# Transformer block with bidirectional gated linear attention, latent attention and feed-forward

A Trainium2 kernel in Tile, and a series of changes to it. Each change is traced through the code, then its result is given.

The kernel runs one block over 512 tokens of width 1024, with most large products formed from high and low parts by three matmuls (`mm3`). The first three of the four gated linear attention heads pass through a software-pipelined loop: while head h goes through `turned`, `queries`, `scores`, `values`, `states` and `out`, the decays of head h+1 are built by `sums` and `exps` from a `Gates` set, and further projections are started and finished in between. SBUF tiles come from shared tags such as `u2` (29 slots) and `u4` (26 slots), weights pass through `wf`, `wh` and `wl`, and PSUM is divided into four `mm` and four `at` banks. Tile derives the semaphores from the tile accesses, and extra edges through `issued_after` hold chosen instructions in program order.

## The inputs

The reference program's inputs, by name, type and shape:

~~~text
x: float32 [1, 512, 1024]
positions: int32 [1, 512]
g_mix: float32 [1, 1024]
w_in: float32 [1, 1024, 5824]
w_gate_f: float32 [1, 16, 512]
b_gate_f: float32 [1, 512]
w_gate_b: float32 [1, 16, 512]
b_gate_b: float32 [1, 512]
g_gla: float32 [1, 1024]
g_q: float32 [1, 384]
w_uq: float32 [1, 384, 768]
g_kv: float32 [1, 256]
w_ukv: float32 [1, 256, 1536]
w_out: float32 [1, 1024, 1024]
g_mlp: float32 [1, 1024]
w_ff1: float32 [1, 1024, 4096]
w_ff2: float32 [1, 4096, 1024]
g_final: float32 [1024]
~~~

## The kernel

This version passes the check below. Parts that the changes do not touch are left out, as marked.

~~~python
from contextlib import ExitStack
import numpy as np
import concourse.bacc as bacc
import concourse.bass as bass
import concourse.tile as tile
from concourse import bass_utils, mybir
from concourse._compat import with_exitstack
from concourse.masks import make_identity
F32 = mybir.dt.float32
F32R = mybir.dt.float32r
I32 = mybir.dt.int32
AF = mybir.ActivationFunctionType
ALU = mybir.AluOpType
AX = mybir.AxisListType
P = 128
S = 512
NT = S // P
D = 1024
KD = D // P
DFF = 4096
EPS = 1e-6
GH, GDV = 4, 256
MH, NOPE, ROPE, MV = 8, 64, 32, 128
HALF = ROPE // 2
QK_SCALE = float((NOPE + ROPE) ** -0.5)
GQ_SCALE = float(P ** -0.5)
INV_NORM = 1.0 / 16.0
C_GQ, C_GK, C_GV, C_GR = 0, 512, 1024, 2048
C_ZG = 3072
C_CQ, C_CKV, C_KR = 3104, 3488, 3744
C_ZA, C_ZB = 3776, 4800
TWO_PI_A = 6.28125
TWO_PI_B = 1.93500518798828125e-3
TWO_PI_C = 3.0199159819567e-7
INV_TWO_PI = float(1.0 / (2.0 * np.pi))
ROUND_MAGIC = 12582912.0
K_INV, K_SIGN = 0, 1
def shape_constants():
    c = np.zeros((P, 2), np.float32)
    p = np.arange(P)
    inv = np.power(np.float32(10000.0), -(np.arange(HALF, dtype=np.float32) / np.float32(HALF)))
    c[:, K_INV] = inv[p % HALF]
    c[:, K_SIGN] = np.where(p % ROPE < HALF, -1.0, 1.0)
    return c
@with_exitstack
def tile_block(ctx: ExitStack, tc: tile.TileContext, t, out: bass.AP):
    nc = tc.nc
    sb = ctx.enter_context(tc.tile_pool(name="sb", bufs=1))
    pp = ctx.enter_context(tc.tile_pool(name="pp", bufs=4, space=bass.MemoryType.PSUM))
    serial = [0]
    def tl(shape, dt, tag, bufs, name):
        serial[0] += 1
        return sb.tile(shape, dt, tag=tag, bufs=bufs, name=f"{name}_{serial[0]}")
    def u2(name, dt=F32, shape=(P, S)):
        return tl(list(shape), dt, "u2", 29, name)
    def u4(name, dt=F32R, shape=(P, 2, S)):
        return tl(list(shape), dt, "u4", 26, name)
    def sm(name, n=4, dt=F32):
        return tl([P, n], dt, "sm", 24, name)
    def ps(tag, name):
        serial[0] += 1
        return pp.tile([P, S], F32, tag=tag, bufs=4, name=f"{name}_{serial[0]}")
    def one(shape, dt, name):
        return sb.tile(shape, dt, tag=name, bufs=1, name=name)
    def raw(x):
        return x.bitcast(F32)
    def mm3(acc, lh, ll, rh, rl, start, stop, onto=False):
        nc.tensor.matmul(acc, lh, rh, start=start, stop=False, skip_group_check=onto)
        nc.tensor.matmul(acc, lh, rl, start=False, stop=False, skip_group_check=onto)
        nc.tensor.matmul(acc, ll, rh, start=False, stop=stop, skip_group_check=onto)
    def split(hi, lo, src, rest=nc.vector):
        nc.scalar.activation(hi, src, AF.Copy)
        rest.tensor_tensor(lo, src, raw(hi), op=ALU.subtract)
    def split_scaled(hi, lo, src, scale):
        nc.scalar.activation(hi, src, AF.Copy, scale=scale)
        nc.vector.scalar_tensor_tensor(lo, src, scale, raw(hi), op0=ALU.mult, op1=ALU.subtract)
    def issued_after(ins, before):
        tc.add_manual_dep(
            ins, before,
            mybir.DependencyInfo(mybir.DependencyClass.NoSync, mybir.DependencyReason.DATA),
            reason="program order",
        )
    def traced():
        return len(nc.cur_bb.bb.instructions)
# ... lines 85 to 93 left out
    SP_ONLY = (mybir.EngineType.SP,)
    PE_ONLY = (mybir.EngineType.PE,)
    SPLITTERS = (mybir.EngineType.Activation, mybir.EngineType.DVE)
    def goes_behind(late, early, engines):
        ins = nc.cur_bb.bb.instructions
        for e in engines:
            a, b = [[i for i in ins[x:y] if i.engine == e] for x, y in (early, late)]
            if a and b:
                issued_after(b[0], a[-1].name)
    V_GLA, V_Q, V_KV, V_MLP, V_BF, V_BB, V_MIX, V_CST = 0, 8, 11, 13, 21, 25, 29, 37
# ... lines 104 to 124 left out
    def load_gates():
        for d, name in (("f", "w_gate_f"), ("b", "w_gate_b")):
# ... lines 127 to 132 left out
            gates[d] = u2(f"gate_{d}", F32R)
    def square_half(rows, c, parts, junk, first):
        n = 0 if first else 1
        nc.scalar.activation(
            junk[:, c * S : (c + 1) * S], rows[:, c * S : (c + 1) * S], AF.Square, accum_out=parts[:, n : n + 1]
        )
        if first:
            nc.gpsimd.tensor_scalar(parts[:, 2:3], parts[:, 0:1], 1.0 / D, EPS, op0=ALU.mult, op1=ALU.add)
    def row_rstd(parts):
        nc.vector.scalar_tensor_tensor(
            parts[:, 3:4], parts[:, 1:2], 1.0 / D, parts[:, 2:3], op0=ALU.mult, op1=ALU.add
        )
        nc.gpsimd.tensor_tensor(parts[:, 3:4], parts[:, 3:4], mhalf, op=ALU.pow)
        return parts[:, 3:4]
    class Flipped:
        def __init__(self, gains, name):
            self.gains, self.name = gains, name
            self.out = [u4(f"{name}T{k}") for k in range(KD)]
            self.banks = {}
# ... lines 152 to 160 left out
        def evacuate(self, half, ks=range(KD)):
            tok = slice(half * 256, half * 256 + 256)
            for k in ks:
                hl = self.out[k]
                src = self.banks[half][k % 4][:, (k // 4) * 256 : (k // 4) * 256 + 256]
                split_scaled(hl[:, 0, tok], hl[:, 1, tok], src, self.gains[:, k : k + 1])
    def stage(nk, nw, name):
        wf = tl([P, nk, nw], F32, "wf", 3, f"{name}f")
        return wf
    def halves(nk, nw, name):
        wh = tl([P, nk, nw], F32R, "wh", 4, f"{name}h")
        wl = tl([P, nk, nw], F32R, "wl", 4, f"{name}l")
        return wh, wl
# ... lines 174 to 182 left out
    def proj_begin(w, col, name, tag="mm"):
        wh, wl = weights(w[:, col : col + P], name)
        return wh, wl, ps(tag, name)
    def begin_late(col, name, tag="mm", w=None):
        wf = stage(KD, P, name)
        nc.sync.dma_start(wf, (w_in if w is None else w)[:, col : col + P].rearrange("(k p) w -> p k w", p=P))
        wh, wl = halves(KD, P, name)
        nc.scalar.activation(wh, wf, AF.Copy)
        def lows():
            nc.vector.tensor_tensor(wl, wf, raw(wh), op=ALU.subtract)
        return (wh, wl, ps(tag, name)), lows
    def proj_run(begun, src, half=None, ks=range(KD)):
        wh, wl, acc = begun
        c = slice(0, S) if half is None else slice(half * 256, half * 256 + 256)
        for k in ks:
            mm3(acc[:, c], wh[:, k, :], wl[:, k, :], src[k][:, 0, c], src[k][:, 1, c], k == 0, k == KD - 1)
        return acc
    def proj_T(col, name, tag="mm"):
        return proj_run(proj_begin(w_in, col, name, tag), xT)
    r_x, r_x2 = one([P, NT], F32, "r_x"), one([P, NT], F32, "r_x2")
    R = one([P, S], F32, "R")
    def feature_rstd(sq, n, name, scaled=False):
        return rstd_diag(feature_sums(sq, name), n, name, scaled)
    def feature_sums(sq, name, tag="at"):
        tot = ps(tag, f"{name}ss")
        for j in range(NT):
            nc.tensor.matmul(tot[:, j : j + 1], sq[:, j * P : (j + 1) * P], ones[:, 0:1], start=True, stop=True)
        return tot
# ... lines 211 to 232 left out
    def spread(diag, name, tag="at"):
        rs = ps(tag, f"{name}rs")
        for x in range(2):
            nc.tensor.matmul(
                rs, ones_r, diag[:, x].rearrange("p a b -> p (a b)"), start=x == 0, stop=x == 1
            )
        return rs
# ... lines 240 to 262 left out
    def add_square(k, before):
        q = u2(f"sq{k}")
        nc.scalar.activation(q, xraw[k], AF.Square)
        if before is not None:
            nc.vector.tensor_tensor(q, q, before, op=ALU.add)
        return q
# ... lines 269 to 296 left out
    def gated(acc, name):
        z = u2(f"z{name}")
        nc.vector.tensor_tensor(z, acc, R, op=ALU.mult)
        th = u2(f"t{name}")
        nc.scalar.activation(th, z, AF.Tanh, scale=0.5)
        return z, th
    def qk_normed(h, x, acc):
        n = u2(f"{'gq' if x == 0 else 'gk'}n{h}")
        if x == 0:
            nc.vector.scalar_tensor_tensor(n, acc, GQ_SCALE, R, op0=ALU.mult, op1=ALU.mult)
        else:
            nc.vector.tensor_tensor(n, acc, R, op=ALU.mult)
        return n
    zb_early = [begun for begun, _ in zb_early]
    qk = {(0, x): qk_normed(0, x, f_accs[x]) for x in range(2)}
    g2 = [gated(f_accs[2 + x], f"b{x}")[1] for x in range(2)]
# ... lines 313 to 317 left out
    def split_gates():
        for d in ("f", "b"):
            nc.scalar.activation(gates[d], wg_raw[d], AF.Copy)
            nc.vector.tensor_tensor(
                gates[d][64:128, :], wg_raw[d][64:128, :], raw(gates[d][64:128, :]), op=ALU.subtract
            )
    def z_chunk_begin(tag):
# ... lines 325 to 330 left out
        return w, ps(tag, "zk")
    def z_chunk_run(begun):
        w, acc = begun
        for k in range(KD):
            for x in range(2):
                nc.tensor.matmul(
                    acc, w[:, k, :], xT[k][:, x, :], start=k == 0 and x == 0, stop=k == KD - 1 and x == 1
                )
        return acc
    def z_chunk_finish(acc):
        both = u2("zkl")
        nc.scalar.activation(both[0:64, :], acc[64:128, :], AF.Copy)
        nc.vector.tensor_tensor(both[0:64, :], acc[0:64, :], both[0:64, :], op=ALU.add)
        nc.vector.tensor_tensor(kr[0:64, :], both[0:64, :], R[0:64, :], op=ALU.mult)
        nc.scalar.activation(z4[0:32, :], kr[0:32, :], AF.Copy)
        nc.vector.tensor_tensor(z4[32:64, :], kr[0:32, :], raw(z4[0:32, :]), op=ALU.subtract)
        nc.vector.tensor_copy(z4[64:128, :], raw(z4[0:64, :]))
        for a, b in ((32, 48), (48, 32)):
            nc.sync.dma_start(kswap[a + 32 : a + 48, :], kr[b : b + HALF, :])
            nc.sync.dma_start(kr[a + 32 : a + 48, :], kr[a : a + HALF, :])
    class Gates:
        def __init__(self, h):
            self.l = u4("l", F32)
            self.ms = []
            for i, d in enumerate(("f", "b")):
                bcol = (V_BF if d == "f" else V_BB) + h
                bias = gvec[:, bcol : bcol + 1]
                acc = ps("mm", f"gate{d}")
                nc.tensor.matmul(acc, gates[d][:, h * P : (h + 1) * P], z4, start=True, stop=True)
                nc.scalar.activation(self.l[:, i], acc, AF.Abs, bias=bias)
                m = u2(f"m{d}")
                nc.vector.tensor_scalar(m, acc, bias, 0.0, op0=ALU.add, op1=ALU.min)
                self.ms.append(m)
            nc.scalar.activation(self.l, self.l, AF.Exp, scale=-1.0)
            self.parts, self.rr, self.dif = {}, {}, {}
        def logs(self):
            nc.scalar.activation(self.l, self.l, AF.Ln, bias=1.0)
        def sums(self, d):
            i = 0 if d == "f" else 1
            rr = tl([P, NT, P + 1], F32, "rr", 2, f"rr{d}")
            nc.gpsimd.memset(rr[:, :, 0:1], 0.0)
            for j in range(NT):
                c = slice(j * P, (j + 1) * P)
                nc.vector.tensor_tensor_scan(
                    rr[:, j, 1:], self.ms[i][:, c], self.l[:, i, c], 0.0, ALU.add, ALU.subtract
                )
            dif = u2(f"dif{d}", F32, (P, NT, P))
            off = 1 if d == "f" else 0
            nc.vector.tensor_tensor(
                dif, rr[:, :, off : off + P], rr[:, :, 64:65].to_broadcast([P, NT, P]), op=ALU.subtract
            )
            self.rr[d], self.dif[d] = rr, dif
        def exps(self, d):
            sign = 1.0 if d == "f" else -1.0
            rr, dif = self.rr[d], self.dif[d]
            ee = u4(f"ee{d}", F32, (P, 2, NT, P))
            nc.scalar.activation(ee[:, 0], dif, AF.Exp, scale=sign * INV_NORM)
            nc.scalar.activation(ee[:, 1], dif, AF.Exp, scale=-sign * INV_NORM)
            v3 = tl([P, 3, NT], F32, "v3", 4, f"v3{d}")
            nc.gpsimd.tensor_copy(v3[:, 0, :], rr[:, :, 64])
            nc.gpsimd.tensor_tensor(v3[:, 1, :], rr[:, :, P], rr[:, :, 64], op=ALU.subtract)
            nc.gpsimd.tensor_copy(v3[:, 2, :], rr[:, :, P])
            e3 = tl([P, 3, NT], F32, "e3", 4, f"e3{d}")
            nc.scalar.activation(e3, v3, AF.Exp, scale=INV_NORM)
            self.parts[d] = ee, e3
    FWD, BWD = (0, 1, 2), (3, 2, 1)
    def gla_near(h, parts):
        near = {d: u4(f"qk{d}", F32, (P, 2, NT, P)) for d in ("f", "b")}
        for x in (1, 0):
            n = qk.pop((h, x))
            for d in ("f", "b"):
                nc.vector.tensor_tensor(
                    near[d][:, x].rearrange("p a b -> p (a b)"), n,
                    parts[d][0][:, x].rearrange("p a b -> p (a b)"), op=ALU.mult,
                )
        return near
    def decays(d, e3):
        fq, fk = (e3[:, 0], e3[:, 1]) if d == "f" else (e3[:, 1], e3[:, 0])
        return fq, fk, e3[:, 2]
    def gla_coefs(parts):
        coefs = {}
        for d, src in (("f", FWD), ("b", BWD)):
            fq, fk, eT = decays(d, parts[d][1])
            c = tl([P, 2], F32, "c3", 4, f"c3{d}")
            first, second = src[0], src[1]
            nc.gpsimd.tensor_tensor(
                c[:, 0:1], fq[:, second : second + 1], fk[:, first : first + 1], op=ALU.mult
            )
            nc.gpsimd.tensor_tensor(
                c[:, 1:2], eT[:, second : second + 1], fk[:, first : first + 1], op=ALU.mult
            )
            coefs[d] = c
        return coefs
    C3 = 3 * P
    class Linear:
        def __init__(self, h, parts, near):
            self.h, self.parts, self.near = h, parts, near
            self.half, self.at = h // 2, (h % 2) * GDV
            self.cols = slice(self.at, self.at + GDV)
        def turned(self):
            self.kt = {}
            for d, src in (("f", FWD), ("b", BWD)):
                bank = ps("at", f"kt{d}")
                for n, j in enumerate(src):
                    nc.tensor.transpose(bank[:, n * P : (n + 1) * P], self.near[d][:, 1, j], ident)
                hl = u4(f"kt{d}")
                split(hl[:, 0, 0:C3], hl[:, 1, 0:C3], bank[:, 0:C3])
                self.kt[d] = hl
        def queries(self):
            self.q = {}
            for d, to in (("f", slice(1, 4)), ("b", slice(0, 3))):
                hl = u4(f"qs{d}")
                src = self.near[d][:, 0, to].rearrange("p a b -> p (a b)")
                split(hl[:, 0, 0:C3], hl[:, 1, 0:C3], src, nc.gpsimd)
                self.q[d] = hl
        def scores(self):
            banks = {}
            for d in ("b", "f"):
                banks[d] = ps("at", f"sc{d}")
                for j in range(NT):
                    nc.tensor.matmul(
                        banks[d][:, j * P : (j + 1) * P], self.near[d][:, 1, j], self.near[d][:, 0, j],
                        start=True, stop=True,
                    )
            bds = u2("bds")
            nc.scalar.activation(bds, banks["b"], AF.Copy)
            for j in range(NT):
                dj = slice(j * P, (j + 1) * P)
                nc.vector.copy_predicated(banks["f"][:, dj], after.bitcast(I32), bds[:, dj])
            hl = u4("sc")
            split(hl[:, 0, :], hl[:, 1, :], banks["f"])
            self.sc = hl
        def values(self):
            banks = [ps("at", f"kv{n}") for n in range(3)]
            self.kv = {}
            for n in range(3):
                for x, (d, src) in enumerate((("f", FWD), ("b", BWD))):
                    acc = banks[n][:, x * GDV : (x + 1) * GDV]
                    k, vt = self.kt[d], v[src[n], self.half]
                    tok = slice(n * P, (n + 1) * P)
                    mm3(acc, k[:, 0, tok], k[:, 1, tok], vt[:, 0, self.cols], vt[:, 1, self.cols], True, True)
                    self.kv[d, n] = acc
        def states(self, coefs):
            self.s = {}
            held = {}
            pairs = [u4(f"st{n}", F32R, (P, 2, 2, GDV)) for n in range(3)]
            def into(d, n, src, scale):
                hl = pairs[n][:, 0 if d == "f" else 1]
                split_scaled(hl[:, 0], hl[:, 1], src, scale)
                self.s[d, FWD[n] + 1 if d == "f" else BWD[n] - 1] = hl
            order = (("f", FWD), ("b", BWD))
            def lows(n):
                for d, src in order:
                    hl, at, scale = parts[d, n]
                    nc.vector.scalar_tensor_tensor(hl[:, 1], at, scale, raw(hl[:, 0]), op0=ALU.mult, op1=ALU.subtract)
            parts = {}
            def highs(n, at, scale):
                for d, src in order:
                    hl = pairs[n][:, 0 if d == "f" else 1]
                    nc.scalar.activation(hl[:, 0], at[d], AF.Copy, scale=scale[d])
                    parts[d, n] = hl, at[d], scale[d]
                    self.s[d, src[n] + (1 if d == "f" else -1)] = hl
            def each(make):
                return {d: make(d, src) for d, src in order}
            fq, fk, eT = (each(lambda d, src: decays(d, self.parts[d][1])[x]) for x in range(3))
            held = each(lambda d, src: u2(f"w{d}", F32, (P, 2, GDV)))
            for d, src in order:
                nc.scalar.activation(held[d][:, 0], self.kv[d, 0], AF.Copy, scale=coefs[d][:, 1:2])
            highs(0, each(lambda d, src: self.kv[d, 0]), each(lambda d, src: coefs[d][:, 0:1]))
            for n in (1, 2):
                for d, src in order:
                    u, j = held[d][:, n - 1], src[n]
                    nc.vector.scalar_tensor_tensor(u, self.kv[d, n], fk[d][:, j : j + 1], u, op0=ALU.mult, op1=ALU.add)
                    if n == 1:
                        m = src[2]
                        nc.scalar.activation(held[d][:, 1], u, AF.Copy, scale=eT[d][:, m : m + 1])
                lows(n - 1)
                to = each(lambda d, src: src[n] + (1 if d == "f" else -1))
                highs(n, each(lambda d, src: held[d][:, n - 1]), each(lambda d, src: fq[d][:, to[d] : to[d] + 1]))
            lows(2)
        def out(self):
            accs = [ps("at", f"gla{self.h}o{j}") for j in range(2)]
            c = self.cols
            os = []
            for i in range(NT):
                o = accs[i // 2][:, (i % 2) * GDV : (i % 2 + 1) * GDV]
                tok = slice(i * P, (i + 1) * P)
                vt = v[i, self.half]
                terms = [(self.sc[:, 0, tok], self.sc[:, 1, tok], vt[:, 0, c], vt[:, 1, c])]
                for d, n in (("f", i - 1), ("b", i)):
                    if (d, i) in self.s:
                        q, st = self.q[d], self.s[d, i]
                        at = slice(n * P, (n + 1) * P)
                        terms.append((q[:, 0, at], q[:, 1, at], st[:, 0], st[:, 1]))
                for n, term in enumerate(terms):
                    mm3(o, *term, n == 0, n == len(terms) - 1)
                os.append(o)
            return os
    SEVEN = (1, 2, 5, 6, 3, 7, 4)
    LO, HI = slice(0, 256), slice(256, S)
    x_left = []
    x_y = []
    def x_sums():
        add = nc.gpsimd.tensor_tensor
        half = KD // 2
        for p in range(half):
            a, b = xraw[p], xraw[p + half]
            y = u2(f"xy{p}")
            add(y[:, LO], a[:, HI], b[:, HI], op=ALU.add)
            add(y[:, HI], y[:, LO], a[:, LO], op=ALU.subtract)
            x_y.append(y)
            upper, lower = xT[p], xT[p + half]
            x_left.append({m: (src[:, 0, c], src[:, 1, c]) for m, src, c in (
                (1, upper, LO), (2, lower, LO), (4, lower, HI),
            )})
        for p in range(half):
            a, b = xraw[p], xraw[p + half]
            z = u2(f"xz{p}")
            add(z[:, LO], a[:, LO], a[:, HI], op=ALU.subtract)
            add(z[:, HI], b[:, LO], x_y[p][:, HI], op=ALU.subtract)
            x_z.append(z)
    x_z = []
    def split_sums(sums, at_lo, at_hi):
        for p, src in enumerate(sums):
            hl = u4(f"xs{at_lo}{p}")
            split(hl[:, 0], hl[:, 1], src)
            x_left[p][at_lo] = hl[:, 0, LO], hl[:, 1, LO]
            x_left[p][at_hi] = hl[:, 0, HI], hl[:, 1, HI]
    class Seven:
        def __init__(self, col, name, sink):
            self.col, self.name, self.sink = col, name, sink
            self.blocks, self.right = [None] * 4, {}
        def load(self, x):
            self.blocks[x] = [u4(f"{self.name}w{x}{g}", F32, (P, 2, S)) for g in range(2)]
            for g in range(2):
                r = ((x // 2) * 4 + 2 * g) * P
# ... lines 567 to 570 left out
        def less(self, dst, x, y):
            for g in range(2):
                nc.vector.tensor_tensor(
                    self.blocks[dst][g], self.blocks[x][g], self.blocks[y][g], op=ALU.subtract
                )
        def right_sums(self, m):
# ... lines 577 to 585 left out
        def right_split(self, m, g):
            x = {1: 0, 2: 2, 5: 0, 6: 0, 3: 3, 7: 1, 4: 2}[m]
            wh, wl = halves(2, S, f"{self.name}{m}{g}")
            split(wh, wl, self.blocks[x][g])
            self.right[m].append((wh, wl))
        def prepare(self, m):
            self.right_sums(m)
            for g in range(2):
                self.right_split(m, g)
        def product(self, m):
            self.multiply(m)
            self.sinks(m)
        def multiply(self, m):
# ... lines 599 to 606 left out
            accs = getattr(self, accs)
            begin = m in (1, 2, 5)
            right = self.right.pop(m)
            for p in range(KD // 2):
                lh, ll = x_left[p][m]
                wh, wl = right[p // 2]
                for rb in range(2):
                    tok = slice(rb * P, (rb + 1) * P)
                    mm3(accs[rb], lh[:, tok], ll[:, tok], wh[:, p % 2, :], wl[:, p % 2, :],
                        begin and p == 0, p == KD // 2 - 1, not begin)
            if m in (1, 5, 6):
                for acc, c in zip(accs, {1: self.c11, 5: self.c22, 6: self.c12}[m]):
                    nc.scalar.activation(c, acc, AF.Copy)
            elif m in (2, 3, 7):
                for acc, c in zip(accs, {2: self.c11, 3: self.c12, 7: self.c22}[m]):
                    nc.vector.tensor_tensor(c, acc, c, op=ALU.add)
        def sinks(self, m):
            if m == 4:
                for rb, acc in enumerate(self.xs):
                    self.sink(2 + rb, 0, acc, u2(f"{self.name}d"))
            elif m in (2, 3, 7):
                for rb, c in enumerate({2: self.c11, 3: self.c12, 7: self.c22}[m]):
                    self.sink(rb + (2 if m == 7 else 0), int(m != 2), c, c)
    g1, v = {}, {}
    def gr_rows(i, half, src, dst):
        th = u2(f"tr{i}{half}")
        nc.scalar.activation(th, src, AF.Tanh, scale=r_half[:, i : i + 1])
        nc.vector.scalar_tensor_tensor(dst, th, 1.0, src, op0=ALU.add, op1=ALU.mult)
        g1[i, half] = dst
    def gv_rows(i, half, src, dst):
        v[i, half] = u4(f"gv{half}{i}")
        split_scaled(v[i, half][:, 0, :], v[i, half][:, 1, :], src, r_x[:, i : i + 1])
    za_gates, held = {}, {}
    def za_gate(f, acc):
        z = u2(f"za{f}")
        nc.vector.tensor_tensor(z, acc, R, op=ALU.mult)
        nc.scalar.activation(z, z, AF.Tanh, scale=0.5)
        gain = gla_gain[:, f : f + 1]
        nc.scalar.activation(z, z, AF.Identity, bias=gain, scale=gain)
        za_gates[f] = z
    def gla_squares(h, os):
        tot = sm(f"gla{h}ss")
        for i, o in enumerate(os):
            junk = u2(f"gla{h}sq")
            nc.scalar.activation(junk[:, 0:GDV], o, AF.Square, accum_out=tot[:, i : i + 1])
        nc.gpsimd.tensor_scalar(tot, tot, 1.0 / GDV, EPS, op0=ALU.mult, op1=ALU.add)
        nc.gpsimd.tensor_tensor(tot, tot, mhalf.to_broadcast([P, NT]), op=ALU.pow)
        nc.gpsimd.tensor_tensor(tot, tot, r_x, op=ALU.mult)
        return tot
    def gla_gated(h, os, rs):
        half, at = h // 2, (h % 2) * GDV
        for i, o in enumerate(os):
            g = g1[i, half][:, at : at + GDV]
            nc.vector.scalar_tensor_tensor(g, o, rs[:, i : i + 1], g, op0=ALU.mult, op1=ALU.mult)
    def gla_turn(h, early=None):
        half, at = h // 2, (h % 2) * GDV
        began = traced()
        for dv in range(2):
# ... lines 665 to 675 left out
    class Latent:
        def __init__(self, col, n, gcol, name):
            self.col, self.n, self.gcol, self.name = col, n, gcol, name
            self.cs, self.sqs, self.begun = [], [], {}
        def begin(self, j):
            self.begun[j] = proj_begin(w_in, self.col + j * P, f"{self.name}{j}")
        def run(self, j):
            acc = proj_run(self.begun.pop(j), xT)
            c = u2(f"{self.name}c{j}")
            nc.scalar.activation(c, acc, AF.Copy, scale=gvec[:, self.gcol + j : self.gcol + j + 1])
# ... lines 686 to 690 left out
            self.sqs.append(s)
        def sums(self):
            self.diag = feature_rstd(self.sqs[-1], self.n * P, self.name, True)
        def normed(self):
# ... lines 695 to 704 left out
    def up_T(wh, wl, src, name):
        acc = ps("mm", name)
        n = len(src)
        for k in range(n):
            mm3(acc, wh[:, k, :], wl[:, k, :], src[k][:, 0, :], src[k][:, 1, :], k == 0, k == n - 1)
        return acc
# ... lines 711 to 766 left out
    NP = 4
    HT = S // 2
# ... lines 769 to 778 left out
    def split_first(left, px, name, rest=nc.vector, g=None, c=slice(0, S)):
        g = u4(f"ga{name}") if g is None else g
        split(g[:, 0, c], g[:, 1, c], px[:, c], rest)
        left[1] = g[:, 0, 0:HT], g[:, 1, 0:HT]
        left[2] = g[:, 0, HT:S], g[:, 1, HT:S]
        return g
    def split_sum(left, src, m_lo, m_hi, name, rest=nc.vector):
        h, l = u2(f"gh{name}", F32R), u2(f"gl{name}", F32R)
        split(h, l, src, rest)
        left[m_lo] = h[:, 0:HT], l[:, 0:HT]
        left[m_hi] = h[:, HT:S], l[:, HT:S]
    def split_corner(left, qx, a22, p, rest=nc.vector):
        c = slice((p % 2) * HT, (p % 2 + 1) * HT)
        split(a22[:, 0, c], a22[:, 1, c], qx[:, HT:S], rest)
        left[4] = a22[:, 0, c], a22[:, 1, c]
    NQ = 4
    FQ = DFF // P // NQ
    w1, w2, w_out = t["w_ff1"][0], t["w_ff2"][0], t["w_out"][0]
    wq = {}
    def block_tiles(x):
        if x not in wq:
            wq[x] = [u4(f"w2_{x}{g}", F32, (P, 2, S)) for g in range(NP // 2)]
        return wq[x]
    def block_rows(w, qd, x, g, pp_):
        r = (qd * FQ + 2 * (2 * g + pp_) + x // 2) * P
        c = (x % 2) * S
        return w[r : r + P, c : c + S]
    def load_w2(qd, x, w=w2, block=None):
        for g, dst in enumerate(block_tiles(x)):
            for pp_ in range(2):
                nc.sync.dma_start(dst[:, pp_, :], block_rows(w, qd, x if block is None else block, g, pp_))
    def load_onto(dst, x, w):
        for g, d in enumerate(block_tiles(dst)):
            rows = w[4 * g * P : 4 * (g + 1) * P, (x % 2) * S : (x % 2 + 1) * S]
            nc.gpsimd.dma_start(d, rows.rearrange("(k t p) w -> p t k w", t=2, p=P)[:, x // 2], accum_op=ALU.add)
    def add_w2(dst, x, y, op):
        for g in range(NP // 2):
            nc.vector.tensor_tensor(wq[dst][g], wq[x][g], wq[y][g], op=op)
    def streamed(m, x, g):
        wf = stage(2, S, f"bo{m}{g}")
        for pp_ in range(2):
            nc.sync.dma_start(wf[:, pp_, :], block_rows(w_out, 0, x, g, pp_))
        wh, wl = halves(2, S, f"bo{m}{g}")
        streams[m, g] = wf
    def split_streamed(m, g):
        wh, wl = halves(2, S, f"bo{m}{g}")
        split(wh, wl, streams.pop((m, g)))
        wo_right.setdefault(m, []).append((wh, wl))
    def split_part(x, g, name):
        wh, wl = halves(2, S, f"{name}{g}")
        split(wh, wl, wq[x][g])
        return wh, wl
    def split_w2(x, name):
        return [split_part(x, g, name) for g in range(NP // 2)]
# ... lines 833 to 844 left out
    def corner(p, rest):
        if p % 2 == 0:
            corners[p // 2] = u4(f"gdo{p}")
        split_corner(wo_left[p], merged[p][1], corners[p // 2], p, rest)
    heads = {}
    def up_units(pr):
# ... lines 851 to 886 left out
        for j in range(2):
            acc = ps("mm", f"uv{pr}{j}")
            for i in range(2):
                tok = slice((2 * j + i) * P, (2 * j + i + 1) * P)
                for k in range(2):
                    mm3(acc[:, i * 256 : i * 256 + 256], ckv[k][:, 0, tok], ckv[k][:, 1, tok],
                        wh[:, k, 128:384], wl[:, k, 128:384], k == 0, k == 1)
            hl = u4(f"v{pr}{j}", F32R, (P, 2, 2, 256))
            flat = [hl[:, x].rearrange("p a b -> p (a b)") for x in range(2)]
            split_scaled(*flat, acc, 0.5)
# ... lines 897 to 915 left out
    def att_normalise(head, qt):
        tot, a, b = tots[head], probs[head, qt], probs[head, qt + 1]
        nc.vector.reciprocal(tot, tot)
        nc.scalar.activation(a, a, AF.Copy, scale=tot[:, 0:1])
        nc.vector.tensor_scalar(b, b, tot[:, 1:2], None, op0=ALU.mult)
    def att_flip(head, qt):
        e = probs.pop((head, qt))
        if qt % 2 == 0:
            pTs[head, qt // 2] = [u4(f"pT{head}{qt}{x}", F32R, (P, NT, 256)) for x in range(2)]
        tp = ps("at", f"tp{head}{qt}")
        for k in range(NT):
# ... lines 927 to 962 left out
    loading = loading, traced()
    def begin(col, name):
        return proj_begin(w_in, col, name)
    def begin_za(f):
        return begin(C_ZA + f * P, f"za{f}")
    def begin_qk(h, x):
        col, name = ((C_GQ, "gq"), (C_GK, "gk"))[x]
        return begin(col + h * P, f"{name}{h}")
    def finish_qk(h, x, begun):
        qk[h, x] = qk_normed(h, x, proj_run(begun, xT))
    def finish_zb(f, begun):
        g2.append(gated(proj_run(begun, xT), f"b{f}")[1])
    fillers = {
        (0, 2): (lambda: begin(C_ZB + 4 * P, "zb4"), lambda w: finish_zb(4, w)),
        (0, 6): (lambda: z_chunk_begin("mm"), z_chunk_run),
        (1, 2): (lambda: begin_qk(1, 0), lambda w: finish_qk(1, 0, w)),
    }
    steps = [(a, m) for a in range(2) for m in SEVEN]
# ... lines 981 to 984 left out
    finish_zb(3, zb_early[1])
    begun = {}
    for n, (a, m) in enumerate(steps[:-4]):
        ahead = steps[n + 2]
# ... lines 989 to 991 left out
        if steps[n + 1] in fillers:
            at = traced()
            begun[steps[n + 1]] = fillers[steps[n + 1]][0]()
            goes_behind((at, traced()), loading, SP_ONLY)
        if n == 1:
# ... lines 997 to 1002 left out
            nc.gpsimd.dma_start(pos_i, t["positions"][0].partition_broadcast(P))
        if (a, m) == (0, 4):
            z_chunk_finish(z_acc)
            split_gates()
        if (a, m) in fillers:
            sevens[a].product(m)
            sevens[ahead[0]].prepare(ahead[1])
            rest = fillers[a, m][1](begun.pop((a, m)))
            if (a, m) == (0, 6):
                z_acc = rest
        elif m == 7:
            sevens[a].multiply(m)
            sevens[ahead[0]].prepare(ahead[1])
            sevens[a].sinks(m)
        else:
            sevens[ahead[0]].prepare(ahead[1])
            sevens[a].product(m)
    in_program_order(summed, (mybir.EngineType.Pool,))
    gv = sevens[1]
    gate = Gates(0)
    gv.right_sums(7)
    gv.right_split(7, 0)
    gate.logs()
    gv.multiply(6)
    gate.sums("f")
    gv.right_split(7, 1)
    gate.exps("f")
    gate.sums("b")
    gv.right_sums(4)
    gv.right_split(4, 0)
    w_k = begin_qk(1, 1)
    gate.exps("b")
    gv.multiply(3)
    gv.multiply(7)
    lin = Linear(0, gate.parts, gla_near(0, gate.parts))
    coefs = gla_coefs(gate.parts)
    gv.right_split(4, 1)
    w_b = begin(C_ZB + 5 * P, "zb5")
    gv.sinks(3)
    gv.sinks(7)
    finish_qk(1, 1, w_k)
    gv.product(4)
    w_a = begin_za(0)
    finish_zb(5, w_b)
    ckv_, cq_ = Latent(C_CKV, 2, V_KV, "ckv"), Latent(C_CQ, 3, V_Q, "cq")
    w_b = begin_za(1)
    gate = Gates(1)
    gate.logs()
    for h in range(GH - 1):
        lin.turned()
        lin.queries()
        lin.scores()
        if h:
            w_b = begin_za(2 * h + 1)
        acc = proj_run(w_a, xT)
        if h < 2:
            w_a = begin_qk(h + 2, 0)
        else:
            ckv_.begin(0)
        lin.values()
        lin.states(coefs)
        gate.sums("f")
        if h < 2:
            w_k, lows = begin_late(C_GK + (h + 2) * P, f"gk{h + 2}")
        else:
            ckv_.begun[1], lows = begin_late(C_CKV + P, "ckv1")
        gate.sums("b")
        past, acc = acc, proj_run(w_b, xT)
        os = lin.out()
        rs = gla_squares(h, os)
        za_gate(2 * h, past)
        lows()
        gate.exps("f")
        gate.exps("b")
        za_gate(2 * h + 1, acc)
        gla_gated(h, os, rs)
        lin = Linear(h + 1, gate.parts, gla_near(h + 1, gate.parts))
        coefs = gla_coefs(gate.parts)
        if h < 2:
            finish_qk(h + 2, 0, w_a)
            gate = Gates(h + 2)
            gate.logs()
            w_a = begin_za(2 * h + 2)
            finish_qk(h + 2, 1, w_k)
        else:
            ckv_.run(0)
            cq_.begin(0)
            ckv_.run(1)
        gla_turn(h)
    in_program_order(fixed, SPLITTERS)
    in_program_order(ordered, PE_ONLY)
    h = GH - 1
    cos, sin = rotary_tables()
    marks = [traced()]
    cq_.run(0)
    marks.append(traced())
    ckv_.sums()
    marks.append(traced())
    for j in (1, 2):
        cq_.begin(j)
        cq_.run(j)
    marks.append(traced())
    goes_behind((marks[1], marks[2]), (marks[0], marks[1]), PE_ONLY)
    goes_behind((marks[2], marks[3]), (marks[1], marks[2]), PE_ONLY)
    ckv = ckv_.normed()
    cq_.sums()
    zb = proj_T(C_ZB + 6 * P, "zb6")
    projected = traced()
    lin.turned()
    lin.queries()
    lin.scores()
    scored = traced()
    goes_behind((projected, scored), (marks[2], projected), PE_ONLY)
    g2.append(gated(zb, "b6")[1])
    at = traced()
    za_gate(6, proj_T(C_ZA + 6 * P, "za6"))
    goes_behind((at, traced()), (projected, scored), PE_ONLY)
    valued = traced()
    lin.values()
    goes_behind((valued, traced()), (at, valued), PE_ONLY)
    lin.states(coefs)
    spreading = traced()
    cq = cq_.normed()
    goes_behind((spreading, traced()), (projected, scored), PE_ONLY)
    za_gate(7, proj_T(C_ZA + 7 * P, "za7"))
    kbuf = rotary_k()
    zb = proj_begin(w_in, C_ZB + 7 * P, "zb7")
    at = traced()
    proj_run(zb, xT, None, range(3))
    mid = traced()
    ro = rotary_q()
    goes_behind((mid, traced()), (at, mid), PE_ONLY)
    g2.append(gated(proj_run(zb, xT, None, range(3, KD)), "b7")[1])
    units = up_units(0)
    for _ in range(3):
        next(units)
    at = traced()
    os = lin.out()
    values = traced()
    for _ in units:
        pass
    goes_behind((values, traced()), (at, values), PE_ONLY)
    rs = gla_squares(h, os)
    gla_gated(h, os, rs)
    LAG_B, LAG_C = 3, 6
    units = up_units(1)
# ... lines 1149 to 1151 left out
    for n in range(4 * MH + LAG_C - 1):
# ... lines 1153 to 1175 left out
        for x, at in (("y", (18, 26, 34)), ("z", (20, 28, 36))):
            if n in at:
                p = at.index(n)
                to = (5, 6) if x == "y" else (7, 3)
                split_sum(wo_left[p], sums_of[p, x], *to, f"{x}o{p}", nc.gpsimd if p < 2 else nc.vector)
        if n in (19, 30):
            p = (19, 30).index(n)
# ... lines 1183 to 1194 left out
        if n == 17:
            at = traced()
            load_w2(0, B21, w_out, B22)
            span["sums"] = at, traced()
        if n == 23:
            load_onto(B21, B11, w_out)
# ... lines 1201 to 1211 left out
    for i in range(NT):
        r = u4(f"h{i}", F32, (P, D))
        nc.sync.dma_start(r, t["x"][0, i * P : (i + 1) * P, :])
        hrow.append(r)
    hparts = {}
    def add_rows(i, c, acc, op=ALU.add):
        hc = hrow[i][:, c * S : (c + 1) * S]
        nc.vector.tensor_tensor(hc, hc, acc, op=op)
    ms_rows = {}
    def first_half_square(i, c):
        hparts[i] = sm(f"hp{i}", 4)
        ms_rows[i] = u4(f"ms{i}", F32, (P, D))
        square_half(hrow[i], c, hparts[i], ms_rows[i], True)
    def second_half_square(i, c):
        square_half(hrow[i], c, hparts[i], ms_rows[i], False)
    def scaled(i, rs):
        m = ms_rows[i]
        nc.vector.tensor_scalar(m[:, 0:S], hrow[i][:, 0:S], rs, None, op0=ALU.mult)
        nc.scalar.activation(m[:, S:D], hrow[i][:, S:D], AF.Copy, scale=rs)
    def flipped(i):
        fm.rows(i, ms_rows[i])
    def prep(m, qd):
# ... lines 1234 to 1244 left out
        if m == 5:
            add_w2(B11, B12, B11, ALU.subtract)
            return split_w2(B11, name)
        if m == 6:
            add_w2(B11, B22, B11, ALU.subtract)
            return split_w2(B11, name)
        if m == 7:
            add_w2(B12, B22, B12, ALU.subtract)
            res = split_w2(B12, name)
            if more:
# ... lines 1255 to 1290 left out
    ORDER = (1, 5, 6, 3, 7, 4, 2)
    def block_product(m, left, right, accs, begin, rb, cols=slice(0, S), out_cols=slice(0, S)):
        tok = slice(rb * P, (rb + 1) * P)
        for p in range(NP):
            lh, ll = left[p][m]
            wh, wl = right[p // 2]
            mm3(accs[rb][:, out_cols], lh[:, tok], ll[:, tok], wh[:, p % 2, cols], wl[:, p % 2, cols],
                begin and p == 0, p == NP - 1, not begin)
# ... lines 1299 to 1306 left out
    def out_square(i, cols, final=True):
        p = hparts[i]
        nc.scalar.activation(ms_rows[i][:, cols], hrow[i][:, cols], AF.Square, accum_out=p[:, 1:2])
        if final:
            return row_rstd(p)
        nc.vector.scalar_tensor_tensor(p[:, 2:3], p[:, 1:2], 1.0 / D, p[:, 2:3], op0=ALU.mult, op1=ALU.add)
    def out_left(i):
        o, rs = ms_rows[i], hparts[i][:, 3:4]
        nc.vector.scalar_tensor_tensor(o[:, 0:S], hrow[i][:, 0:S], rs, gfin[:, 0:S], op0=ALU.mult, op1=ALU.mult)
    def out_store(i):
        o, rs = ms_rows[i], hparts[i][:, 3:4]
        nc.scalar.activation(o[:, S:D], o[:, S:D], AF.Copy, scale=rs)
        nc.sync.dma_start(out[0, i * P : (i + 1) * P, 0:S], o[:, 0:S])
        (nc.scalar if i == 1 else nc.sync).dma_start(out[0, i * P : (i + 1) * P, S:D], o[:, S:D])
# ... lines 1321 to 1498 left out
def build(arrays):
    nc = bacc.Bacc("TRN2", target_bir_lowering=False, num_devices=1, dynamic_dma_scratch_size=8192)
    t = {
        n: nc.dram_tensor(f"in_{n}", list(a.shape), mybir.dt.from_np(a.dtype), kind="ExternalInput").ap()
        for n, a in arrays.items()
    }
    out = nc.dram_tensor("out_0", [1, S, D], F32, kind="ExternalOutput").ap()
# ... lines 1506 to 1523 left out
~~~

## The check

Each version is built for the chip and then run in the instruction-level simulator with its race detector on. The run must end, and the outputs must be finite and agree with the reference within bounds. A version can fail by a data race (a PSUM bank conflict among them), a semaphore race, a deadlock, NaN or inf, wrong values, a read of memory that it has not written, or a refusal by the build. The simulator fills memory that was never written with NaN and refuses most reads of bytes that still belong to an earlier tile. Tile gives a tile its slot at its first write; tiles of one tag take their slots in the order in which the code first writes them, while other ready work may be reordered; a deadlock over slots is found when the kernel is built.

## Change 1, to the kernel above

~~~diff
--- before.py
+++ after.py
@@ -1052,8 +1052,9 @@
         lin.turned()
         lin.queries()
         lin.scores()
-        if h:
-            w_b = begin_za(2 * h + 1)
+        w_b = begin_za(2 * h + 1)
+        gate = Gates(h + 1)
+        gate.logs()
         acc = proj_run(w_a, xT)
         if h < 2:
             w_a = begin_qk(h + 2, 0)
~~~

The change makes every pass of the head loop call `begin_za(2 * h + 1)`, `Gates(h + 1)` and `gate.logs()` after `lin.scores()`, while the calls before the loop and at its tail stay. Two things are to be checked: whether the `u2`, `u4`, `wh` and `wl` slots of sets never read are released without deadlock, and whether `proj_run(w_b, xT)` and `gate.sums` receive column 2h+1 and head h+1.

In a `Gates` set that is never summed, `self.l` (one `u4` slot) is touched by two `AF.Abs`, one `AF.Exp` and one `AF.Ln`, and each of the two `ms` tiles (`u2`) by one `tensor_scalar`. All stand before the next `Gates` call and ask for no further SBUF slot. Once they have run, the set returns one `u4` and two `u2` slots, exactly what the next set takes. At `h == 0` the first za1 weights lose their name `w_b` before `proj_run`; with za0 and the new za1 they make three sets against four `wh` and four `wl` slots, and no matmul reads the dropped set. Their `ps` tile is never written, so it takes no bank.

The loop runs h = 0, 1, 2. `w_b` becomes za1, za3, za5 before `proj_run(w_b, xT)`, since `begin_qk` goes to `w_a` and `begin_late` to `w_k` or `ckv_.begun[1]`. `gate` becomes `Gates(1)`, `Gates(2)`, `Gates(3)` on fresh tiles, with one `logs()` before `gate.sums`. The tail's `Gates(h + 2)` binds only after `gla_near(h + 1, gate.parts)`, and the next pass replaces it.

Verdict: it passes the check.

Result: the version passed the check.

## Change 2, on top of change 1

~~~diff
--- before.py
+++ after.py
@@ -1068,21 +1068,19 @@
         else:
             ckv_.begun[1], lows = begin_late(C_CKV + P, "ckv1")
         gate.sums("b")
-        past, acc = acc, proj_run(w_b, xT)
+        za_gate(2 * h, acc)
+        lows()
+        acc = proj_run(w_b, xT)
         os = lin.out()
-        rs = gla_squares(h, os)
-        za_gate(2 * h, past)
-        lows()
         gate.exps("f")
         gate.exps("b")
-        za_gate(2 * h + 1, acc)
-        gla_gated(h, os, rs)
+        rs = gla_squares(h, os)
         lin = Linear(h + 1, gate.parts, gla_near(h + 1, gate.parts))
         coefs = gla_coefs(gate.parts)
+        gla_gated(h, os, rs)
+        za_gate(2 * h + 1, acc)
         if h < 2:
             finish_qk(h + 2, 0, w_a)
-            gate = Gates(h + 2)
-            gate.logs()
             w_a = begin_za(2 * h + 2)
             finish_qk(h + 2, 1, w_k)
         else:
~~~

The change drops `Gates(h + 2)` and its `logs()` from the loop's tail, runs `za_gate(2 * h, acc)` and `lows()` earlier, and runs `gla_gated` and the second `za_gate` after `gla_near`. Two things are to be checked: whether `gate` is head h+1 with `logs()` done when `gate.sums` reads it, and whether the `mm` bank in `acc` keeps its projection until `za_gate(2 * h + 1, acc)`.

In the version it starts from, `gate = Gates(h + 1)` and `gate.logs()` follow `lin.scores()` in each of the passes h = 0, 1, 2. The `AF.Ln` of `logs` writes `self.l`, and the scans of `gate.sums` read it, so Tile orders the scans behind it. The dropped tail calls bound heads 2 and 3, which the next pass bound again before any `gate.sums`. Heads 1, 2 and 3 therefore still reach `sums`, `exps`, `gla_near` and `gla_coefs`.

`za_gate(2 * h, acc)` reads the first bank before `acc = proj_run(w_b, xT)` rebinds the name to another `ps("mm", ...)` tile. Up to `za_gate(2 * h + 1, acc)`, `lin.out` takes two `at` banks, and `exps`, `gla_squares` and `gla_near` write SBUF tiles. The next `mm` write, in `finish_qk` or `ckv_.run(0)`, comes afterwards, with four banks in the tag, and the release of `acc` waits for its reader. The earlier `za_gate(2 * h, acc)` takes its `u2` tile while two `dif` tiles live, as it did when `exps` stood behind it. The two banks of `os` are held until `gla_gated` has read them.

Verdict: it passes the check.

Result: the version passed the check.

## Change 3, on top of change 2

~~~diff
--- before.py
+++ after.py
@@ -1045,16 +1045,12 @@
     w_a = begin_za(0)
     finish_zb(5, w_b)
     ckv_, cq_ = Latent(C_CKV, 2, V_KV, "ckv"), Latent(C_CQ, 3, V_Q, "cq")
-    w_b = begin_za(1)
-    gate = Gates(1)
-    gate.logs()
     for h in range(GH - 1):
         lin.turned()
         lin.queries()
         lin.scores()
-        w_b = begin_za(2 * h + 1)
-        gate = Gates(h + 1)
-        gate.logs()
+        if h:
+            w_b = begin_za(2 * h + 1)
         acc = proj_run(w_a, xT)
         if h < 2:
             w_a = begin_qk(h + 2, 0)
~~~

The change removes the `w_b` and `gate` set-up before the head loop, removes `Gates(h + 1)` and `gate.logs()` inside it, and calls `begin_za(2 * h + 1)` only when `h` is nonzero. Two things are to be checked: whether `w_b` holds the `za1` weights when `proj_run(w_b, xT)` runs at `h == 0`, and whether `gate` belongs to head h+1 when `gate.sums` and `gate.exps` run.

Before the loop, the last line that binds `w_b` is `w_b = begin(C_ZB + 5 * P, "zb5")`, consumed by `finish_zb(5, w_b)`. At `h == 0` the test `if h:` is false, so `proj_run(w_b, xT)` unpacks that same tuple. It multiplies the weights from column 4800 + 640 = 5440 into the same tile again, where za1 starts at 3776 + 128 = 3904. `za_gate(1, acc)` then stores in `za_gates[1]` a gate made from zb5. The accesses are legal, as a further use merely lengthens the tile's life.

The last binding of `gate` is `gate = Gates(0)`, which reads columns 0 to 127 of `gates[d]` and the bias columns 21 and 25. With both `Gates` calls gone, all three passes run `gate.sums` and `gate.exps` on that object. Heads 1, 2 and 3 need columns 128 to 511 and biases 22 to 24 and 26 to 28. `gla_near(h + 1, gate.parts)` and `gla_coefs(gate.parts)` instead scale their queries, keys and states by head 0's decays. The build and all waits are satisfied, and the output is wrong.

Verdict: it gives wrong values.

Result: the version gave wrong values.

~~~text
output 0 (1, 512, 1024): relative error 4.915e-01 (under 2e-2 is asked for); farthest at (0, 253, 444): 8.815261840820312 for 0.3355678915977478
~~~

## Change 4, to the kernel above

~~~diff
--- before.py
+++ after.py
@@ -1045,9 +1045,6 @@
     w_a = begin_za(0)
     finish_zb(5, w_b)
     ckv_, cq_ = Latent(C_CKV, 2, V_KV, "ckv"), Latent(C_CQ, 3, V_Q, "cq")
-    w_b = begin_za(1)
-    gate = Gates(1)
-    gate.logs()
     for h in range(GH - 1):
         lin.turned()
         lin.queries()
~~~

The change removes the three lines before the head loop that call `begin_za(1)`, `Gates(1)` and `gate.logs()`, and leaves the loop itself as it was. Two things are to be checked: whether `gate` at `h == 0` carries head 1's decays into `gate.sums`, `gate.exps` and `gla_near(h + 1, gate.parts)`, and whether `w_b` at `h == 0` holds the weights and bank of `za1` for `proj_run(w_b, xT)`.

`gate = Gates(0)` is the binding that stands before the loop once the three lines are gone, and its `logs()` has already run. In the pass `h == 0`, `gate.sums` scans the `ms` and `l` tiles of that object again, and `gate.exps` forms `ee` and `e3` from them. They rest on columns 0 to 127 of `gates[d]` and bias columns 21 and 25; head 1 needs columns 128 to 255 and biases 22 and 26. `gla_near(1, gate.parts)` multiplies head 1's queries and keys by head 0's decays, and `gla_coefs` carries them into its states. The tail binds `Gates(2)` and later `Gates(3)`, so head 1 alone gets wrong decays.

`w_b` was last bound by `begin(C_ZB + 5 * P, "zb5")`, and `if h:` skips the call at `h == 0`. `proj_run(w_b, xT)` repeats the projection from column 5440 instead of 3904, in zb5's tile, and `za_gate(1, acc)` makes `za_gates[1]` of it. Both faults read tiles that were properly written, so the build and the waits are satisfied and the values are wrong.

Verdict: it gives wrong values.

Result: the version gave wrong values.

~~~text
output 0 (1, 512, 1024): relative error 3.829e-01 (under 2e-2 is asked for); farthest at (0, 308, 143): -8.92172908782959 for -1.3829160928726196
~~~
